# A change to a kernel

A Trainium2 kernel in Tile. Each change is traced through the code before it is run; then its result is given, and at the end why.

## The inputs

From the reference program:

~~~python
D_MODEL = 2048
BATCH = 1
SEQ = 256
DEPTH = 1
D_MIX = D_MODEL
HG_DK = 128
HG_DV = 128
HG_WIDTH = D_MIX // 2
HG_HEADS = HG_WIDTH // HG_DV
HG_QK = HG_HEADS * HG_DK
GDN_DK = 128
GDN_DV = 128
GDN_WIDTH = D_MIX - HG_WIDTH
GDN_HEADS = GDN_WIDTH // GDN_DV
GDN_QK = GDN_HEADS * GDN_DK
CONV_K = 4
CHUNK = 64
D_FF = 4 * D_MODEL
N_MOD = 6
EPS = 1e-6
HG_COLS = 2 * HG_QK + 2 * HG_WIDTH
GDN_CONV_CH = 2 * GDN_QK + GDN_WIDTH
GDN_COLS = GDN_CONV_CH + GDN_WIDTH + 2 * GDN_HEADS
IN_COLS = HG_COLS + GDN_COLS
HEAD_DIM = 64
Q_BLOCK = 128
RMS_EPS = 1e-6
MASK_VALUE = -1e30
ALIBI_MAX_EXP = 8.0
FOX_HEADS = 7
NSA_HEADS = 8
NSA_KV_GROUPS = 2
NSA_CMP_LEN = 32
NSA_CMP_STRIDE = 16
NSA_SEL_BLOCK = 64
NSA_TOP_N = 16
NSA_WINDOW = 512
NSA_FORCE_SCORE = 1e4
DIL_CONFIGS = ((128, 1), (512, 4), (2048, 16))
DIL_HEADS_PER_GROUP = 3
DIL_HEADS = DIL_HEADS_PER_GROUP * len(DIL_CONFIGS)
DIFF_HEADS = 4
DIFF_QK_DIM = 64
DIFF_V_DIM = 2 * DIFF_QK_DIM
NSA_KV = NSA_KV_GROUPS * HEAD_DIM
def setup_inputs(seed=0):
    out = dict(first_inputs(seed))
    for name, value in second_inputs(seed + 1).items():
        if name != "x":
            out[name + "_2"] = value
    return out
def setup_inputs(seed=0):
    import zlib
    import numpy as np
    out = dict(_drawn_inputs(seed))
    spreads = {}
    factors = {'post_mix_norm': 3.46,
     'pre_ffn_norm': 3.545,
     'post_ffn_norm': 3.823,
     'hg_norm': 4.441,
     'gdn_norm': 5.573,
     'ada_b_2': 2.953,
     'norm_mix_g_2': 8.0,
     'norm_ffn_g_2': 8.0,
     'fox_f_bias_2': 40.287,
     'nsa_cmp_pos_2': 7.829,
     'diff_lambda_2': 6.421,
     'diff_subln_g_2': 49.244,
     'final_norm_g_2': 21.22}
    for name, (base, spread) in spreads.items():
        noise = np.random.default_rng([zlib.crc32(name.encode()), seed]).standard_normal(out[name].shape)
        drawn = base * np.exp(spread * noise) if base else spread * noise
        out[name] = __import__('jax').numpy.asarray(drawn.astype(out[name].dtype))
    for name, factor in factors.items():
        out[name] = (out[name] * factor).astype(out[name].dtype)
    return out
~~~

## The kernel

This version passes the check below. Parts that the changes do not touch are left out, as marked.

~~~python
from collections import deque
from contextlib import ExitStack
from functools import partial
import concourse.bass as bass
import concourse.tile as tile
from concourse import mybir
from concourse._compat import with_exitstack
F32 = mybir.dt.float32
FR = mybir.dt.float32r
U8 = mybir.dt.uint8
BF = mybir.dt.bfloat16
AF = mybir.ActivationFunctionType
ALU = mybir.AluOpType
AX = mybir.AxisListType
ADD, SUB, MUL, MAX = ALU.add, ALU.subtract, ALU.mult, ALU.max
T = 256
D = 2048
# ... lines 18 to 21 left out
UK = 2
# ... lines 23 to 54 left out
        ok = (dist >= 0) & (np.arange(16)[None] < 15)
        b[:, B_CD + tl * 16:B_CD + (tl + 1) * 16] = np.where(ok, -dist, NEG)
        b[:, B_CM + tl * 16:B_CM + (tl + 1) * 16] = ok
    b[:, B_VB:B_VB + 8] = (r // 16) == np.arange(8)[None]
    return c
# ... lines 60 to 70 stand in the diff
    adas = ((I["w_ada"][0], I["b_ada"][0]), (I["ada_w_2"][0], I["ada_b_2"][0]))
    cst = I["cst"]
    def row_bcast(ap, n):
        return bass.AP(tensor=ap.tensor, offset=ap.offset, ap=[[0, 128], [1, n]])
    def opener(name, side, **kw):
        cm = tc.tile_pool(name=name, side=side, **kw)
        p = cm.__enter__()
        return p, (lambda: cm.__exit__(None, None, None))
    cp = ctx.enter_context(tc.tile_pool(name="cp", bufs=1))
    rawp = ctx.enter_context(tc.tile_pool(name="raw", bufs=1))
    hlp = ctx.enter_context(tc.tile_pool(name="hl", bufs=1))
    accp = ctx.enter_context(tc.tile_pool(name="acc", bufs=4))
    hTp = ctx.enter_context(tc.tile_pool(name="hT", bufs=1))
    oTp = ctx.enter_context(tc.tile_pool(name="oT", bufs=1))
    sm = ctx.enter_context(tc.tile_pool(name="sm", bufs=4))
    w2 = ctx.enter_context(tc.tile_pool(name="w2", bufs=4))
    psg = ctx.enter_context(tc.tile_pool(name="psg", bufs=4, space=PSUM))
# ... lines 88 to 93 left out
    ONE = {"th32", "lb0", "lb1", "lb2", "lams", "lf", "lfx", "cx", "cs", "hid", "s2", "xs"}
    def small(shape, tag):
        n = 1 if tag in ONE or tag[:2] in ("sp", "sq", "cm") else 2 if tag[-1] in "01" and tag[:2] in ("ss", "rk", "rq", "s1", "sv") else 4
        return sm.tile([128] + shape, F32, name=tag, tag=tag, bufs=n)
    def mm(o, l, r, start=True, stop=True):
        i = pe.matmul(o, l, r, start=start, stop=stop, skip_group_check=True)
        if dbg is not None and "_mark" in dbg:
# ... lines 101 to 107 stand in the diff
    slots = deque((i, hlp) for i in range(HL_BUFS))
    accs = {}
    def add_w(pieces, nk, n):
        items.append({"pieces": pieces, "nk": nk, "n": n})
        return len(items) - 1
    def add_ada(blk, v, q, kp, fin, row):
        items.append({"ada": (blk, v, q, kp), "fin": fin, "row": row})
    def dma_to(n):
        while st["d"] < min(n, len(items)) and rslots:
            it = items[st["d"]]
            st["d"] += 1
            it["rs"] = k, p = rslots.popleft()
            raw = p.tile([128, UK * 512], F32, name="raw", tag=f"raw{k}")
            it["raw"] = raw
            if "ada" in it:
                blk, vs, q, kp = it["ada"]
                c0 = vs[0] * D + q * 512
                w = adas[blk][0]
                if kp == 0:
                    for v in vs:
                        a = accp.tile([128, 512], F32, name="acc", tag="acc")
# ... lines 129 to 144 stand in the diff
            return False
        it = items[i]
        if "ada" not in it:
            if not slots:
                return False
        st["p"] += 1
        dma_to(len(items))
        if "ada" in it:
            blk, vs, q, kp = it["ada"]
            for k in range(2):
                v, kt = (vs[0], 2 * kp + k) if len(vs) == 1 else (vs[k], kp)
                a = accs[blk, v, q]
                sc = csil[:, blk * 16 + kt:blk * 16 + kt + 1]
                w = it["raw"][:, k * 512:(k + 1) * 512]
# ... lines 159 to 162 left out
            if it["fin"]:
                it["fin"]()
        else:
            n_ = it["nk"] * it["n"]
            it["slot"] = k, p = slots.popleft()
            h = p.tile([128, UK * 512], FR, name="wh", tag=f"wh{k}")
            l = p.tile([128, UK * 512], FR, name="wl", tag=f"wl{k}")
            act.activation(h[:, :n_], it["raw"][:, :n_], AF.Copy)
            (low or (pool if it.get("low") else dve)).tensor_tensor(l[:, :n_], it["raw"][:, :n_], h[:, :n_], op=SUB)
            it["h"] = h[:, :n_].rearrange("p (k n) -> p k n", k=it["nk"])
            it["l"] = l[:, :n_].rearrange("p (k n) -> p k n", k=it["nk"])
        del it["raw"]
        if it["rs"][0] < st["r"]:
            rslots.append(it["rs"])
        return True
    def prep_to(n):
        while st["p"] < n:
            assert prep()
    def more_slots(name):
        p, close = opener(name, "right", bufs=1)
        slots.extend((HL_BUFS + k, p) for k in range(2))
        st["n"] = HL_BUFS + 2
        return close
    def fewer_slots():
        st["n"] = HL_BUFS
        for s in [s for s in slots if s[0] >= HL_BUFS]:
            slots.remove(s)
    def used(i):
        del items[i]["h"], items[i]["l"]
# ... lines 192 to 198 stand in the diff
            next(q)
        except StopIteration:
            return
        pri.appendleft(q)
# ... lines 203 to 228 stand in the diff
        while (pri or fillers) and not until():
            if pri:
                pri_step()
            fill_step(True)
    def units(w, r0, nkt, c0, n):
        u = []
        for k in range(0, nkt, UK):
            ap = w[r0 + k * 128:r0 + (k + UK) * 128, c0:c0 + n].rearrange("(k p) f -> p k f", p=128)
            u.append(([(0, 128, 0, UK, 0, ap)], UK, n))
        return u
    def units_p(w, cols):
        n = sum(b - a for a, b in cols)
        u = []
        for k in range(0, KT, UK):
            ps, o = [], 0
            for a, b in cols:
                ps.append((0, 128, 0, UK, o, w[k * 128:(k + UK) * 128, a:b].rearrange("(k p) f -> p k f", p=128)))
                o += b - a
            u.append((ps, UK, n))
        return u
    class Block:
        def __init__(s, kind, us, kts, src, done, n=512, hook=None):
# ... lines 251 to 256 stand in the diff
    def banks():
        return [psg.tile([128, 512], F32, name="g", tag="g") for _ in range(2)]
    def mm_s(b, pts, it, kk, pos, ts):
        xh, xl = b.src(b.kts[pos])
        wh, wl = it["h"][:, kk], it["l"][:, kk]
# ... lines 262 to 266 left out
    def mm_t(b, pts, it, kk, pos):
        xh, xl = b.src(b.kts[pos])
# ... lines 269 to 274 left out
        for c in range(4):
            o = pts[c // 2][:, (c % 2) * 256:(c % 2) * 256 + 256]
            cs = slice(c * 128, (c + 1) * 128)
            for j, (x, w) in enumerate(((xh, wh), (xl, wh), (xh, wl))):
                mm(o, w[:, cs], x, pos == 0 and j == 0 and c % 2 == 0, last and j == 2)
    def run_units(b, pts, idx, pos):
        for i in idx:
            prep_to(i + 1)
            it = items[i]
# ... lines 284 to 295 left out
    def run(b):
        mark(b)
        pts = banks()
        run_units(b, pts, b.idx, 0)
        if b.done:
            pri.append(b.done(pts))
    def run_last(parts, done, script=()):
        script = iter(script)
        got = {}
        for t in range(2):
            for b, get, idx in parts:
                mark(b)
                if t == 0:
                    got[b] = get()
                pts = got[b]
                pos = len(b.kts) - sum(items[i]["nk"] for i in idx)
                for i in idx:
                    prep_to(i + 1)
                    for kk in range(items[i]["nk"]):
                        mm_s(b, pts, items[i], kk, pos, (t,))
# ... lines 316 to 318 left out
                        if t:
                            for f in next(script, ()):
                                f()
                        fill(not t)
                done(b, pts, t)
# ... lines 324 to 326 left out
    def run_first(b, script, last=False):
# ... lines 328 to 330 left out
        lead = min(len(slots) + sum("h" in items[i] for i in b.idx if i < st["p"]), 8)
        for idx in (b.idx[:lead], b.idx[lead:]):
            p0 = 2 * b.idx.index(idx[0]) if idx else 0
            for t in range(2):
                pos = p0
                if t and last:
                    fewer_slots()
                for i in idx:
                    prep_to(i + 1)
                    for kk in range(UK):
                        while hT["n"][t] <= pos:
                            for f in next(script):
                                f()
                        mm_s(b, pts, items[i], kk, pos, (t,))
# ... lines 345 to 348 left out
                        for f in next(script, ()):
# ... lines 350 to 352 left out
        if b.done:
            pri.append(b.done(pts))
    c0 = cp.tile([128, 384], F32, name="c0")
# ... lines 356 to 387 left out
    for blk in range(2):
        for i in range(2):
            act.dma_start(r[blk * 64 + i * 32:blk * 64 + i * 32 + 32], rview(adas[blk][1][i * 3 * D:(i * 3 + 2) * D]))
    act.dma_start(rows[2][0:96], I["gdn_conv_w"][0].rearrange("j (b p) -> (j b) p", p=128))
# ... lines 392 to 399 left out
    def first_cols():
        rslots.extend((RAW_BUFS + k, pro) for k in range(3))
        dma_to(len(items))
# ... lines 403 to 434 left out
    def col_gen(blk, v, q):
        a = accs.pop((blk, v, q))
        name = (("mix1", "ffn1"), ("mix2", "ffn2"))[blk][v // 3]
        p = mx()
        if blk == 0 and v < 2:
            for k in range(4):
                mm(p[:, k:k + 1], a[:, k * 128:(k + 1) * 128], ones[:, 0:1])
        else:
            for k in range(4):
                pe.transpose(p[:, k * 128:(k + 1) * 128], a[:, k * 128:(k + 1) * 128], ident)
            red = small([4], "red")
            junk = wt("junk")
            for k in range(4):
                act.activation(junk[:, k * 128:(k + 1) * 128], p[:, k * 128:(k + 1) * 128], AF.Copy, accum_out=red[:, k:k + 1])
            p = red
            yield
        b0 = 128 + blk * 64 + (v // 3) * 32 + (v % 3) * 16 + q * 4
        ks = slice(q * 4, q * 4 + 4)
        if v % 3 == 0:
            dve.tensor_add(AB[name][1][:, ks], p[:, 0:4], cols[:, b0:b0 + 4])
        else:
            tmp = small([4], "colt")
            dve.tensor_add(tmp, p[:, 0:4], cols[:, b0:b0 + 4])
            dve.scalar_tensor_tensor(AB[name][0][:, ks], tmp, 1.0, NORM[name][:, ks], op0=ADD, op1=MUL)
    def row_gen(blk, v, q, key, mul):
        while key not in gws:
            yield
        while not slots:
            yield
        slot = k, p = slots.popleft()
        a = accs.pop((blk, v, q))
        t = p.tile([128, UK * 512], FR, name="ah", tag=f"wh{k}")
        h, l = t[:, 0:512], t[:, 512:1024]
        act.activation(h, a, AF.Copy)
        dve.tensor_tensor(l, a, h, op=SUB)
        yield 3
        if slot[0] < st["n"]:
            slots.append(slot)
        p = mx()
        mm(p, ones_r, h, True, False)
        mm(p, ones_r, l, False, True)
        o = gws[key][:, q * 512:(q + 1) * 512]
        if mul:
            dve.tensor_tensor(o, p, o, op=MUL)
        else:
            act.activation(o, p, AF.Copy)
        gwn[key] = gwn.get(key, 0) + 1
    gwn = {}
    ADA = []
    def ada_vecs(blk, vs, key=None, mul=False):
        n = 8 * len(vs)
        for q in range(4):
            for kp in range(n):
                fin = None
                if kp == n - 1:
                    if key is None:
                        fin = lambda q=q: [add(col_gen(blk, v, q), 5) for v in vs]
                    else:
                        fin = lambda q=q: add(row_gen(blk, vs[0], q, key, mul), 5)
                ADA.append((blk, vs, q, kp, fin, key is not None))
    def rsq(dst, src, scale, n):
        dve.tensor_scalar(dst, src, scale, EPS, op0=MUL, op1=ADD)
        pool.tensor_tensor(dst, dst, mhalf[:, :n], op=ALU.pow)
    hT = {}
    def new_hT(quads=range(4)):
        if 0 in quads:
            hT["n"] = [0, 0]
        for a in "hl":
            for q in quads:
                hT[a, q] = hTp.tile([128, 4, T], FR, name=f"hT{a}{q}", tag=f"hT{a}{q}")
    def hsrc(kt):
        return hT["h", kt // 4][:, kt % 4], hT["l", kt // 4][:, kt % 4]
    def split_evac(h, l, p, scale=None, bias=None):
        sh = [128] + list(p.shape[1:])
        if scale is None:
# ... lines 510 to 519 left out
        if bias is None:
# ... lines 521 to 534 left out
    def x_step(t, c):
        cs = slice(c * 512, (c + 1) * 512)
        x, y = g["x"][:, t, cs], g["y"][:, t, cs]
        dve.scalar_tensor_tensor(x, y, r1[:, t:t + 1], x, op0=MUL, op1=ADD)
        sq = wt("sq")
        act.activation(sq, x, AF.Square, accum_out=ssp[:, t, c:c + 1])
    def x_scale(t, c):
        cs = slice(c * 512, (c + 1) * 512)
        x, y = g["x"][:, t, cs], g["y"][:, t, cs]
# ... lines 544 to 567 left out
    def turn(post, name):
# ... lines 569 to 571 left out
        sa, sb = ([[sc(t, c) for c in cs] for t in range(2)] for cs in ((0, 1), (2, 3)))
        if post:
            early = [nop, [ss(0), gl(0), pp] + [up(0, c) for c in range(4)], nop, nop, nop, nop, nop, [ss(0)],
                     sa[0], [*sb[0], pp], nop, [q(name, 0, 0)]]
            late = [[pd, ss(1), gl(1)], [q(name, 0, 1), pp], [up(1, 0), up(1, 1)], [up(1, 2), up(1, 3)], [pp], [q(name, 0, 2)],
                    [ss(1)], [*sa[1], *sb[1]], [q(name, 1, 0)], [pd], [q(name, 1, 1)], [q(name, 0, 3)], nop, [q(name, 1, 2)], nop,
                    [q(name, 1, 3)]]
        else:
            early = [nop, [ss(0), pp], nop, sa[0], [pd], sb[0], [q(name, 0, 0)], [pp], [q(name, 0, 1)], nop, nop]
            late = [[ss(1)], [pd], [*sa[1], *sb[1]], [q(name, 0, 2)], [q(name, 1, 0)], [pp], [q(name, 1, 1)],
                    [q(name, 0, 3)], nop, [q(name, 1, 2)], nop, [q(name, 1, 3)]]
        return early, late
    blocks = {}
    order = []
    def plan(key, b):
        blocks[key] = b
        order.append(key)
# ... lines 589 to 618 left out
    def ev_copy(key, n=512):
# ... lines 620 to 624 left out
    def ev_gate(key, after=None):
# ... lines 626 to 634 left out
    def ev_conv(key, part, half, after=None):
# ... lines 636 to 675 left out
        la, be = g["la"], g["beta"]
# ... lines 677 to 683 left out
        dve.tensor_scalar(be, be, 0.5, 0.5, op0=MUL, op1=ADD)
# ... lines 685 to 690 left out
    def head_out(o, p, rq, sg, wcol, dst, tl):
# ... lines 692 to 694 left out
        src = o if p is None else p
# ... lines 696 to 777 left out
        la, be, eg = g["la"][:, tl, hh], g["beta"][:, tl, hh], g["eg"][:, tl, hh]
# ... lines 779 to 921 left out
        def f():
            add(gd_gen(half, 0))
            add(gd_gen(half, 1))
# ... lines 925 to 949 left out
    def ev_y(c, first, fin=None):
# ... lines 951 to 958 left out
        act.activation(sq, o, AF.Square, accum_out=ssp[:, t, c:c + 1])
# ... lines 960 to 966 left out
        act.activation(sq, x, AF.Square, accum_out=ssp[:, t, c:c + 1])
# ... lines 968 to 996 left out
        act.activation(sq, x, AF.Square, accum_out=ssp[:, t, c:c + 1])
    def last_res0(pts):
        a, b = (mid_res(0, pts[t], t) for t in range(2))
        for _ in zip(a, b):
# ... lines 1001 to 1007 left out
        act.activation(sq, x, AF.Square, accum_out=ssp[:, t, c:c + 1])
# ... lines 1009 to 1062 left out
    def ev_T(key, scale=None, after=None):
        def ev(pts):
            g[key] = g["tp"].tile([128, 4, T], F32, name=key, tag="t4")
# ... lines 1066 to 1076 left out
    def ev_S(key, n, o=0, after=None):
# ... lines 1078 to 1126 left out
    def fox_pre():
# ... lines 1128 to 1132 left out
        dve.tensor_add(x, fv[:, :, 448:455], g["fbias"][:, None, :].to_broadcast([128, 2, 7]))
# ... lines 1134 to 1144 left out
        for pr in range(4):
            add(fox_gen(pr))
            yield
            yield
    def fox_gen(pr):
# ... lines 1150 to 1152 left out
        while not g["Sfree"]:
            yield
        slot, S = s_slot()
# ... lines 1156 to 1158 left out
        for i, h in enumerate(hs):
            b = slice(i * 64, i * 64 + 64)
            heads.append((g["qA"][b, pr], g["kB"][b, pr],
                          (ident[b, i * 64 + h:i * 64 + h + 1].to_broadcast([64, 128]), g["ncum"][b, :]), fm, 1.0))
        n = len(hs)
        scores(heads, S, nm, sums, [list(range(n))])
# ... lines 1165 to 1170 left out
        for i in range(n):
            PTs.append(transposed(S, i))
# ... lines 1173 to 1178 left out
        g["Sfree"].append(slot)
        g["fox_done"] = g.get("fox_done", 0) + 1
    def dil_gen(i0):
        cb = g["cb"]
        while not g["Sfree"]:
            yield
        slot, S = s_slot()
# ... lines 1186 to 1188 left out
        for gg in range(3):
            h = 3 * gg + i0
# ... lines 1191 to 1195 left out
            heads.append((q, k, None, cb[:, B_D0 + gg * 384:B_D0 + (gg + 1) * 384], SL9[h]))
# ... lines 1197 to 1202 left out
        for gg in range(3):
            dve.tensor_sub(e[:, gg], mn, nm[:, gg])
# ... lines 1205 to 1211 left out
        for gg in range(3):
            normalise(S, gg, f[:, gg])
        yield 3
        for gg in range(3):
            h = 3 * gg + i0
            PT = transposed(S, gg)
# ... lines 1218 to 1224 left out
        g["Sfree"].append(slot)
        g["dil_done"] = g.get("dil_done", 0) + 1
    def start_dil():
        for i in range(3):
            add(dil_gen(i))
    def cmp_pre():
        g["cx2"], g["cw1"], g["cslots"] = [], [], []
        for i in range(2):
            k, S = s_slot()
            g["cslots"].append(k)
# ... lines 1235 to 1241 stand in the diff
        for i in range(2):
# ... lines 1243 to 1251 stand in the diff
        x2, w1, slots = g["cx2"], g["cw1"], g["cslots"]
        p = mx()
        pe.transpose(p[:, 0:32], pos[0:32], ident[0:32, 0:32])
        dve.tensor_copy(posT, p[:, 0:32])
        yield
        kcT, vcb = g["kcT"], g["vcb"]
        for i in range(2):
            p = mx()
            for l in range(16):
                xx = x2[i].rearrange("p g (c s) -> p g c s", s=16)[:, :, l // 8:l // 8 + 16, 2 * l % 16]
                mm(p[0:64, 0:32].rearrange("p (g c) -> p g c", g=2), w1[i][:, l], xx, l == 0, l == 15)
            for l in range(16):
                mm(p[0:64, 32:33], w1[i][:, l], posT[:, i * 16 + l:i * 16 + l + 1], False, l == 15)
            pb, x, u, th = (small([33], f"cm{a}") for a in range(4))
            act.activation(pb[0:64], p[0:64, 0:33], AF.Copy)
            g["Sfree"].append(slots[i])
# ... lines 1268 to 1299 left out
        for t in range(2):
            p2 = [mx(), mx()]
            for h in range(8):
                b = slice((h % 2) * 64, (h % 2) * 64 + 64)
                gg = h // 4
                mm(p2[h % 2][:, h * 16:h * 16 + 16], qG[b, h // 2, t * 128:(t + 1) * 128], kcT[b, gg * 16:gg * 16 + 16])
# ... lines 1306 to 1308 left out
        mxv, sc_ = small([2, 8], "cx"), small([2, 8], "cs")
# ... lines 1310 to 1324 left out
        for j in range(4):
            add(nsa_gen(j))
            yield
            yield
    def nsa_gen(j):
        cb = g["cb"]
        al = cb[:, B_AL:B_AL + 384]
        while not g["Sfree"]:
            yield
        slot, S = s_slot()
# ... lines 1335 to 1337 left out
        gg = j // 2
        for i in range(2):
            b = slice(i * 64, i * 64 + 64)
            for br in range(2):
                k = g["kvH"][b, 2 + br] if i == gg else g["ksw"][b, br]
                heads.append((g["qG"][b, j], k, None, al, SL8[2 * j + i]))
# ... lines 1344 to 1366 left out
    def diff_gen(h):
# ... lines 1368 to 1371 left out
        slot, S = s_slot()
# ... lines 1373 to 1389 left out
        vs = slice(h * 128, (h + 1) * 128)
# ... lines 1391 to 1399 left out
        on = wt("on")
# ... lines 1401 to 1415 left out
    def blkT(key, cols, scale=None, after=None):
        plan(key, Block("T", units_p(w_in2, cols), KS, hsrc, ev_T(key, scale, after)))
    def blkS(key, cols, n, name, o=0, after=None):
# ... lines 1419 to 1432 left out
    def units_o2(kts, c):
        u = []
        cs = slice(c * 512, (c + 1) * 512)
# ... lines 1436 to 1485 left out
    for ch, nq in ((0, 4), (1, 4), (2, 3)):
# ... lines 1487 to 1490 left out
        for c in range(4):
            plan(("dn", ch, c), Block("S", units(w_d, ch * 2048, 4 * nq, c * 512, 512), list(range(4 * nq)), rsrc,
# ... lines 1493 to 1515 left out
    LOW.update({**{(n, h): 1 for n, h in (("zq",0),("zk",0),("zq",1),("zk",1),("zv",1))}, **{(n,h):2 for n,h in (("zv",0),("gg",0),("hq",1),("hf",1),("hv",1),("hg",1),("gg",1))}})
    ai = n_first
    wide = [blocks[k] for k in (("hq", 0), ("hf", 0), ("hv", 0))]
    order = [k for k in order if blocks[k] not in wide]
# ... lines 1520 to 1525 left out
    for q in range(4):
        q_end.append(len(items))
        nxt = list(q_items[q + 1]) if q < 3 else []
        for i, b in enumerate([b for b in wide for _ in range(2)]):
            b.idx.append(add_w(*b.us[2 * q + i % 2]))
            items[-1]["low"] = True
            for _ in range((0, 4, 4, 4, 2, 2)[i]):
# ... lines 1533 to 1536 left out
    for endkey, ntot in phases:
        hi = order.index(endkey) + 1
        tot = sum(len(blocks[k].us) * weight(k) for k in order[lo:hi])
        tot = tot * 0.5 if endkey[0] == "up" else tot - (3 if endkey[0] == "pA" else 0 if endkey == "fdv" else 24)
        a0, na = ai, ntot - ai
        done = 0.0
        for k in order[lo:hi]:
            b = blocks[k]
            b.idx = []
            for u in b.us:
                b.idx.append(add_w(*u))
                items[-1]["low"] = k in LOW and len(b.idx) % LOW[k] == 0
                done += weight(k)
                while ai < ntot and (ai - a0) < na * done / tot:
# ... lines 1551 to 1553 left out
    ps["m"], close_m = opener("psms", None, bufs=2, space=PSUM)
    psx, close_psx = opener("psx", None, bufs=2, space=PSUM)
    first_cols()
    x = pro.tile([128, 2, D], F32, name="x")
    act.dma_start(x, I["x"][0].rearrange("(t p) d -> p t d", p=128))
    xnT = pro.tile([128, KT, T], F32, name="xnT")
    def x_pre():
        junk = xnT.rearrange("p k t -> p (k t)")[:, 0:D]
        s2 = small([2], "xs")
        for t in range(2):
            act.activation(junk, x[:, t], AF.Square, accum_out=s2[:, t:t + 1])
# ... lines 1565 to 1572 left out
                    pe.transpose(p[:, j * 256 + t * 128:j * 256 + t * 128 + 128],
                                 x[:, t, (2 * k + j) * 128:(2 * k + j + 1) * 128], ident)
            act.activation(xnT[:, 2 * k:2 * k + 2], p.rearrange("p (a b) -> p a b", a=2), AF.Copy)
    new_hT()
    pts = [banks(), banks(), [psx.tile([128, 512], F32, name="gx", tag="gx") for _ in range(2)]]
    A, B = AB["mix1"]
    def tidy():
        while pri:
            pri_step()
        while fillers:
            fill_step(True)
    for i in range(16):
        prep_to(i + 1)
        if i == 4:
            more_cols()
        if i == 10:
            x_pre()
            xnT_gen()
    for q in range(4):
# ... lines 1592 to 1603 left out
        for b, pt in zip(wide, pts):
# ... lines 1605 to 1607 left out
            for i in b.idx[2 * q:2 * q + 2]:
                prep_to(i + 1)
                for kk in range(UK):
                    if b.kind == "S":
                        mm_s(b, pt, items[i], kk, pos, (0, 1))
                    else:
                        mm_t(b, pt, items[i], kk, pos)
# ... lines 1615 to 1617 left out
                while n < len(items) and "ada" in items[n]:
                    n += 1
                prep_to(n)
            if q == 3:
                prep()
                prep()
                for _ in b.done(pt):
# ... lines 1625 to 1632 left out
    act.dma_start(g["dtb"][:, 0:8], row_bcast(I["gdn_dt_bias"][0], 8))
    act.dma_start(g["dtb"][:, 8:16], row_bcast(I["gdn_a_log"][0], 8))
# ... lines 1635 to 1637 left out
    gpool, close_gp = opener("gp", "left", bufs=1)
    g["gp"] = gpool
    g["quads"] = 0
    def quad(i):
        if i == 3:
            t = tuple(hTp.tile([128, 4, T], FR, name=f"oq{a}", tag=f"hT{a}3") for a in "hl")
        else:
            t = tuple(oTp.tile([128, 4, T], FR, name=f"o{a}{i}", tag=f"o{a}{i}") for a in "hl")
# ... lines 1646 to 1650 left out
    g["gg"] = gpool.tile([128, 2, 512], F32, name="gg")
    while pri:
# ... lines 1653 to 1655 left out
    ps["m"], close_m = opener("psm", None, bufs=4, space=PSUM)
    for half in range(2):
        for n in ("hq", "hf", "hv", "hg", "zq", "zk", "zv", "gg"):
            if half == 0 and n in ("hq", "hf", "hv"):
                continue
            if half == 0 and n == "zq":
                run(blocks["ab"])
            if half == 1 and n == "hq":
                drain(lambda: g.get("hg_done") == 0)
            if half == 1 and n == "zq":
                drain(lambda: g.get(("gd_done", 0)) == 2)
            run(blocks[n, half])
    while pri:
        pri_step()
    drain(lambda: g.get("hg_done") == 1)
    close_hp()
    yp, close_y = opener("yp", "right", bufs=1)
    g["y"] = yp.tile([128, 2, D], F32, name="y")
    g["gw"] = yp.tile([128, D], F32, name="gw")
    def new_gw(key, norm):
        gwn.pop(key, None)
        if norm is not None:
            act.dma_start(g["gw"], row_bcast(I[norm][0], D))
        gws[key] = g["gw"]
    new_gw("gt_m", "post_mix_norm")
    for c in range(4):
        run(blocks["oA", c])
    drain(lambda: g.get(("gd_done", 1)) == 2)
    while pri:
# ... lines 1685 to 1687 left out
    xp, close_x = opener("xp", "right", bufs=1)
    g["x"] = xp.tile([128, 2, D], F32, name="xres")
    act.dma_start(g["x"], I["x"][0].rearrange("(t p) d -> p t d", p=128))
    drain(lambda: gwn.get("gt_m") == 4)
    run(blocks["oB", 0])
    new_hT(range(3))
    close_more = more_slots("hl2")
    early, late = turn(True, "ffn1")
    def done_o(b, pts, t):
        c = [blocks["oB", c] for c in range(4)].index(b)
        ev_y_t(c, False, fin_norm, pts[t], t)
    run_last([(blocks["oB", c], mbanks if c == 1 else banks, blocks["oB", c].idx) for c in (1, 2, 3)], done_o, early)
    new_hT((3,))
    rp, close_r = opener("rp", "left", bufs=1)
    g["rp"] = rp
    for ch in range(4):
        for q in range(4):
            if (ch, q) == (0, 0):
                run_first(blocks["f1", 0, 0], late)
                new_gw("gt_f", "post_ffn_norm")
            else:
                run(blocks["f1", ch, q])
        while pri:
            pri_step()
        for c in range(4):
            if ch == 3 and c == 0:
                drain(lambda: gwn.get("gt_f") == 4)
            if (ch, c) != (3, 3):
                run(blocks["f2", ch, c])
    early, late = turn(True, "mix2")
# ... lines 1718 to 1724 stand in the diff
        ev_y_t(3, False, fin_norm, pts[t], t)
    new_hT()
    b = blocks["f2", 3, 3]
    pts = banks()
    run_units(b, pts, b.idx[:2], 0)
    run_last([(b, lambda: pts, b.idx[2:])], done_f, early)
    close_r()
    cpool, close_cp = opener("cbp", "left", bufs=1)
# ... lines 1733 to 1736 left out
    run_first(blocks["fv"], late, True)
# ... lines 1738 to 1740 left out
    tpool, close_tp = opener("tp", "left", bufs=6)
    g["tp"] = tpool
    ppool, close_pp = opener("pp", "left", bufs=1)
    g["pp"] = ppool
    g["Sfree"] = [0, 1, 2]
    mp, close_mp = opener("mp2", "left", bufs=1)
# ... lines 1747 to 1750 left out
    g["fbias"] = mp.tile([128, 7], F32, name="fbias")
    g["gates"] = mp.tile([128, 2, 24], F32, name="gates")
    g["kcT"] = mp.tile([128, 32], F32, name="kcT")
    g["ksw"] = mp.tile([128, 2, T], F32, name="ksw")
    g["vcb"] = mp.tile([128, 8, 64], F32, name="vcb")
    g["PcT"] = mp.tile([128, T], F32, name="PcT")
# ... lines 1757 to 1770 stand in the diff
    dve.tensor_reduce(lams, lamp, axis=AX.X, op=ADD)
    act.activation(lams, lams, AF.Exp)
    dve.tensor_sub(g["nlam"], lams[:, 1:2], lams[:, 0:1])
    dve.tensor_scalar(g["nlam"], g["nlam"], -(0.8 - 0.6), None, op0=ADD)
    for i in range(3):
        oT[i] = tuple(oTp.tile([128, 4, T], FR, name=f"o2{a}{i}", tag=f"o{a}{i}") for a in "hl")
    cmp_pre()
    for n in ("qG", "kvH", "sv", "qA", "kB", "qC", "kD", "dv0", "dv1"):
        run(blocks[n])
    drain(lambda: g.get("nsa_done") == 4)
    run(blocks["qE"])
    run(blocks["kF"])
    drain(lambda: g.get("fox_done") == 4)
    g["fdv"] = cpool.tile([128, 2, 512], F32, name="fdv", tag="v4")
    run(blocks["fdv"])
    while pri:
        pri_step()
    oT[3] = tuple(hTp.tile([128, 4, T], FR, name=f"oq2{a}", tag=f"hT{a}3") for a in "hl")
    drain(lambda: g.get("dil_done") == 3)
# ... lines 1790 to 1792 left out
    yp, close_y = opener("yp2", "right", bufs=1)
# ... lines 1794 to 1796 left out
    for c in range(4):
        run(blocks["pA", c])
        while pri and c == 3:
            pri_step()
        if c == 3:
            add(pre_mul(2))
    add(pre_mul(3))
    drain(lambda: g.get("diff_done") == 4)
    while pri:
# ... lines 1806 to 1809 left out
    xp, close_x = opener("xp2", "right", bufs=1)
    g["x"] = xp.tile([128, 2, D], F32, name="xres2")
    for t in range(2):
        pool.dma_start(g["x"][:, t], xd[t * 128:(t + 1) * 128, :])
    drain()
    pri.append(pre_add())
    b = blocks["pB", 0]
    pts = banks()
    run_units(b, pts, b.idx, 0)
    pri.append(last_res0(pts))
    new_hT(range(3))
    close_more = more_slots("hl3")
    early, late = turn(False, "ffn2")
    def done_p(b, pts, t):
        c = [blocks["pB", c] for c in range(4)].index(b)
        if c == 1:
            pri.append(mid_res(1, pts[t], t))
# ... lines 1827 to 1830 left out
    run_last([(blocks["pB", c], mbanks if c == 1 else banks, blocks["pB", c].idx) for c in (1, 2, 3)], done_p, early)
    new_hT((3,))
    rp, close_r = opener("rp2", "left", bufs=1)
# ... lines 1834 to 1836 left out
    for ch, nq in ((0, 4), (1, 4), (2, 3)):
        for q in range(nq):
            if (ch, q) == (0, 0):
                run_first(blocks["ga", 0, 0], late)
            else:
                run(blocks["ga", ch, q])
            run(blocks["up", ch, q])
        while pri:
            pri_step()
        for c in range(4):
            if ch == 2 and c == 0:
                drain(lambda: gwn.get("g2") == 4)
            if (ch, c) != (2, 3):
                run(blocks["dn", ch, c])
    x = g["x"]
    ov = out[0].rearrange("(t p) d -> p t d", p=128)
    fin = rp.tile([128, D], F32, name="fing", tag="sg2")
    act.dma_start(fin, row_bcast(I["final_norm_g_2"], D))
    def pre_out():
        yield from pre_res((3,))
        for c in range(3):
            for t in range(2):
                cs = slice(c * 512, (c + 1) * 512)
                pool.tensor_tensor(x[:, t, cs], x[:, t, cs], fin[:, cs], op=MUL)
                yield
    def done_d(b, pts, t):
        last_res(3, pts[t], t)
        dve.tensor_mul(x[:, t, 1536:], x[:, t, 1536:], fin[:, 1536:])
        ssum(t)
        for c in (0, 1, 2, 3):
            cs = slice(c * 512, (c + 1) * 512)
            if c % 2:
# ... lines 1869 to 1875 stand in the diff
    run_units(b, pts, b.idx[:2], 0)
    run_last([(b, lambda: pts, b.idx[2:])], done_d)
    close_more()
    close_r()
    close_x()
    close_y()
    close_m()
_INS = ['x', 'c', 'w_ada', 'b_ada', 'pre_mix_norm', 'post_mix_norm', 'pre_ffn_norm', 'post_ffn_norm', 'w_in',
        'hg_lb_logits', 'hg_norm', 'gdn_conv_w', 'gdn_a_log', 'gdn_dt_bias', 'gdn_norm', 'w_out', 'w_ff1', 'w_ff2',
        'c_2', 'ada_w_2', 'ada_b_2', 'norm_mix_g_2', 'norm_ffn_g_2', 'w_in_2', 'fox_f_bias_2', 'nsa_cmp_w1_2',
        'nsa_cmp_w2_2', 'nsa_cmp_pos_2', 'diff_lambda_2', 'diff_subln_g_2', 'w_out_2', 'ffn_w_gate_2',
        'ffn_w_up_2', 'ffn_w_down_2', 'final_norm_g_2']
_OUTS = [((1, 256, 2048), 'float32')]
def kernel(**inputs):
# ... lines 1890 to 1896 left out
    for name in _INS + ["cst"]:
        a = _consts() if name == "cst" else _np.ascontiguousarray(inputs[name])
        arrays[f"in_{name}_dram"] = a
        args[name] = nc.dram_tensor(f"in_{name}_dram", a.shape, _mybir.dt.from_np(a.dtype), kind="ExternalInput").ap()
    outs = [nc.dram_tensor(f"out_{i}_dram", s, _mybir.dt.from_np(_np.dtype(d)), kind="ExternalOutput").ap()
            for i, (s, d) in enumerate(_OUTS)]
    with _tile.TileContext(nc) as tc:
        two_blocks(tc, args, outs[0])
    r = _run(nc, [arrays], core_ids=[0])
    return r.results[0]["out_0_dram"]
~~~

## The check

Each version is built for the chip and then run in the instruction-level simulator with its race detector on. The run must end, and the outputs must be finite and agree with the reference within bounds. A version can fail by a data race, a semaphore race, a deadlock, NaN or inf, wrong values, a read of memory that it has not written, or a refusal by the build. The simulator fills memory that was never written with NaN and refuses most reads of bytes that still belong to an earlier tile. Tile gives a tile its slot at its first write; tiles of one tag take their slots in the order in which the code first writes them, while other ready work may be reordered; a deadlock over slots is found when the kernel is built.

## Change 1, to the kernel above

~~~diff
--- before.py
+++ after.py
@@ -60,11 +60,97 @@
 def _slopes(n):
     import numpy as np
     return [float(v) for v in np.asarray(2.0 ** (-8.0 * np.arange(1, n + 1) / n), np.float32)]
+class _Clock:
+    def __init__(s):
+        s.t = {"pe": 0.0, "dve": 0.0, "act": 0.0, "pool": 0.0, "dma": 0.0}
+        s.wr, s.rd, s.keys, s.count = {}, {}, {}, {}
+        s.end = 0.0
+    def key(s, ap):
+        t = ap.tensor
+        n = t.name
+        k = s.keys.get(n)
+        if k is None:
+            tag = getattr(t, "tag", None)
+            if tag is None:
+                k = n
+            else:
+                bufs = t.bufs or t.tag_meta.bufs
+                c = s.count.get(tag, 0)
+                s.count[tag] = c + 1
+                k = (tag, c % bufs)
+                if n != k:
+                    f = max(s.rd.get(k, 0.0), s.wr.get(k, (0.0, ""))[0])
+                    s.rd[k] = f
+            s.keys[n] = k
+        return k
+    def cost(s, eng, op, out, ins):
+        n = 1
+        for x in (out if op != "tensor_reduce" and op != "activation" else ins[0]).shape[1:]:
+            n *= x
+        if eng == "pe":
+            if op == "transpose":
+                return max(n, 128) * 0.417e-3 * 2
+            if ins[0].dtype == FR:
+                return n * 0.417e-3 * (1 if n >= 256 else 4) + 2.5e-3
+            return 4 * 0.417e-3 * max(n, 128)
+        if eng == "dve":
+            if op == "tensor_scalar" and all(x.space != bass.MemoryType.PSUM for x in ins):
+                return n * 0.521e-3 + 0.07
+            return n * 1.042e-3 + 0.07 + (0.06 if op == "scalar_tensor_tensor" else 0.0)
+        if eng == "act":
+            return n * 0.833e-3 + 0.1
+        if op == "tensor_tensor":
+            return n * 2.2e-3 + 0.1
+        return n * 1.5e-3 + 0.1
+    def run(s, eng, op, out, ins, accs):
+        outs = [s.key(o) for o in [out] + accs]
+        inks = [s.key(i) for i in ins]
+        if op == "dma_start":
+            n = 4
+            for x in out.shape:
+                n *= x
+            q = "dma"
+            d = n / 340e3
+        else:
+            q = eng
+            d = s.cost(eng, op, out, ins)
+            if accs:
+                d += 0.1
+        start = s.t[q]
+        for k in inks + outs:
+            w = s.wr.get(k)
+            if w:
+                start = max(start, w[0] + (0.0 if eng == "pe" == w[1] else 0.06 if w[1] == q else 0.13))
+        for k in outs:
+            start = max(start, s.rd.get(k, 0.0))
+        e = start + d
+        s.t[q] = e
+        done = e + (2.0 if q == "dma" else 0.0)
+        for k in inks:
+            s.rd[k] = max(s.rd.get(k, 0.0), done)
+        for k in outs:
+            s.wr[k] = (done, q)
+        if q != "pe":
+            s.end = max(s.end, done)
+class _Eng:
+    def __init__(s, clk, name, eng):
+        s.clk, s.name, s.eng = clk, name, eng
+    def __getattr__(s, op):
+        f = getattr(s.eng, op)
+        def call(out, *a, **kw):
+            r = f(out, *a, **kw)
+            acc = [v for k, v in kw.items() if k == "accum_out" and v is not None]
+            ins = [v for v in list(a) + [v for k, v in kw.items() if k != "accum_out"] if hasattr(v, "tensor")]
+            s.clk.run(s.name, op, out, ins, acc)
+            return r
+        return call
 @with_exitstack
 def two_blocks(ctx, tc, I, out, dbg=None):
     nc = tc.nc
     PSUM = bass.MemoryType.PSUM
-    pe, dve, act, pool = nc.tensor, nc.vector, nc.scalar, nc.gpsimd
+    clk = _Clock()
+    pe, dve, act, pool, sync = (_Eng(clk, n, e) for n, e in (
+        ("pe", nc.tensor), ("dve", nc.vector), ("act", nc.scalar), ("pool", nc.gpsimd), ("sync", nc.sync)))
     w_in, w_out, w_ff1, w_ff2 = (I[n][0] for n in ("w_in", "w_out", "w_ff1", "w_ff2"))
     w_in2, w_out2 = I["w_in_2"][0], I["w_out_2"][0]
     w_g, w_u, w_d = (I[n][0] for n in ("ffn_w_gate_2", "ffn_w_up_2", "ffn_w_down_2"))
@@ -101,7 +187,7 @@
             dbg["_marks"].append((dbg.pop("_mark"), str(getattr(i, "ins", i).name)))
     def dump(name, ap):
         if dbg and name in dbg:
-            nc.sync.dma_start(dbg[name], ap)
+            sync.dma_start(dbg[name], ap)
     items = []
     st = {"d": 0, "p": 0, "n": HL_BUFS, "r": RAW_BUFS + 3}
     rslots = deque((i, rawp) for i in range(RAW_BUFS))
@@ -129,16 +215,16 @@
                         accs[blk, v, q] = a
                         if it["row"]:
                             pool.memset(a, 0.0)
-                            nc.sync.dma_start(a[0:1, :], adas[blk][1][c0:c0 + 512].rearrange("(o n) -> o n", o=1))
+                            sync.dma_start(a[0:1, :], adas[blk][1][c0:c0 + 512].rearrange("(o n) -> o n", o=1))
                 if len(vs) == 1:
                     src = w[kp * 256:(kp + 1) * 256, c0:c0 + 512].rearrange("(k p) n -> p k n", p=128)
                 else:
                     src = w[kp * 128:(kp + 1) * 128, vs[0] * D:(vs[1] + 1) * D].rearrange("p (v n) -> p v n", v=2)[:, :, q * 512:(q + 1) * 512]
-                nc.sync.dma_start(raw.rearrange("p (k n) -> p k n", k=2), src)
+                sync.dma_start(raw.rearrange("p (k n) -> p k n", k=2), src)
             else:
                 v = raw[:, :it["nk"] * it["n"]].rearrange("p (k n) -> p k n", k=it["nk"])
                 for p0, p1, k0, k1, o, ap in it["pieces"]:
-                    nc.sync.dma_start(v[p0:p1, k0:k1, o:o + ap.shape[-1]], ap)
+                    sync.dma_start(v[p0:p1, k0:k1, o:o + ap.shape[-1]], ap)
     def prep(low=None):
         i = st["p"]
         if i >= len(items):
@@ -192,7 +278,7 @@
         if items[i]["slot"][0] < st["n"]:
             slots.append(items[i]["slot"])
     pri, fillers = deque(), []
-    now, credit, rate, gap = [0], [0.0], [1.0], [2]
+    lag = [0.0, 4.0, 4.0]
     def pri_step():
         q = pri.popleft()
         try:
@@ -203,26 +289,26 @@
     def fill_step(force=False):
         k = None
         for i, (at, q) in enumerate(fillers):
-            if (force or at <= now[0]) and (k is None or at < fillers[k][0]):
+            if (force or at <= clk.t["pe"] + lag[0]) and (k is None or at < fillers[k][0]):
                 k = i
         if k is None:
             return False
         at, q = fillers.pop(k)
+        clk.end = 0.0
         try:
-            n = next(q)
+            next(q)
         except StopIteration:
             return True
-        fillers.append((max(now[0], at) + (n or gap[0]), q))
+        fillers.append((clk.end if clk.end else max(at, clk.t["pe"]) + 0.3, q))
         return True
     def add(q, late=0):
-        fillers.append((now[0] + late, q))
+        fillers.append((clk.t["pe"] + late, q))
     def fill(more=True):
-        now[0] += 1
         if pri:
             pri_step()
-        credit[0] = min(credit[0] + rate[0], 3.0)
-        while credit[0] >= 1.0 and fill_step():
-            credit[0] -= 1.0
+        for _ in range(2):
+            if clk.t["dve"] - clk.t["pe"] > lag[1] or clk.t["act"] - clk.t["pe"] > lag[2] or not fill_step():
+                break
         if more:
             prep()
     def drain(until=lambda: False):
@@ -251,6 +337,7 @@
             s.kind, s.us, s.kts, s.src, s.done, s.n, s.hook = kind, us, kts, src, done, n, hook
     def mark(b):
         if dbg is not None:
+            dbg.setdefault("_est", []).append(([k for k in blocks if blocks[k] is b][0], dict(clk.t)))
             dbg["_mark"] = [k for k in blocks if blocks[k] is b][0]
     def mbanks():
         return [mx(), mx()]
@@ -1235,7 +1322,7 @@
             x2, w1 = S[:, 0:544].rearrange("p (g t) -> p g t", g=2), S[:, 544:1568].rearrange("p (l e) -> p l e", l=16)
             g["cx2"].append(x2)
             g["cw1"].append(w1)
-            nc.sync.dma_start(w1, I["nsa_cmp_w1_2"][0, i].rearrange("(l p) e -> p l e", p=128))
+            sync.dma_start(w1, I["nsa_cmp_w1_2"][0, i].rearrange("(l p) e -> p l e", p=128))
             pool.memset(x2[:, :, 255:272], 0.0)
     def cmp_mid():
         H = g["kvH"]
@@ -1243,9 +1330,9 @@
             x2 = g["cx2"][i]
             for gg in range(2):
                 b = slice(gg * 64, gg * 64 + 64)
-                nc.sync.dma_start(x2[0:64, gg, 0:256], H[b, i, :])
-                nc.sync.dma_start(x2[64:128, gg, 0:255], H[b, i, 1:256])
-                nc.sync.dma_start(g["ksw"][64 - gg * 64:128 - gg * 64, i], H[b, 2 + i])
+                sync.dma_start(x2[0:64, gg, 0:256], H[b, i, :])
+                sync.dma_start(x2[64:128, gg, 0:255], H[b, i, 1:256])
+                sync.dma_start(g["ksw"][64 - gg * 64:128 - gg * 64, i], H[b, 2 + i])
     def cmp_gen():
         cb = g["cb"]
         w2t, pos, posT = g["cw2"], g["cpos"], g["cposT"]
@@ -1718,7 +1805,7 @@
     dram = ctx.enter_context(tc.tile_pool(name="xd", bufs=1, space=bass.MemoryType.DRAM))
     xd = dram.tile([T, D], F32, name="xspill")
     def spill(t):
-        nc.sync.dma_start(xd[t * 128:(t + 1) * 128, :], g["x"][:, t])
+        sync.dma_start(xd[t * 128:(t + 1) * 128, :], g["x"][:, t])
     late[1].append(partial(spill, 0))
     late[6].append(partial(spill, 1))
     def done_f(b, pts, t):
@@ -1757,14 +1844,14 @@
     g["cw2"] = mp.tile([128, 128], F32, name="cw2")
     g["cpos"] = mp.tile([128, 128], F32, name="cpos")
     g["cposT"] = mp.tile([128, 32], F32, name="cposT")
-    nc.sync.dma_start(g["fbias"], row_bcast(I["fox_f_bias_2"][0], 7))
+    sync.dma_start(g["fbias"], row_bcast(I["fox_f_bias_2"][0], 7))
     for i in range(2):
-        nc.sync.dma_start(g["cw2"][0:64, i * 64:(i + 1) * 64], I["nsa_cmp_w2_2"][0, i])
-    nc.sync.dma_start(g["cpos"][0:32], I["nsa_cmp_pos_2"][0].rearrange("i (a l) d -> (i a) (l d)", l=2))
+        sync.dma_start(g["cw2"][0:64, i * 64:(i + 1) * 64], I["nsa_cmp_w2_2"][0, i])
+    sync.dma_start(g["cpos"][0:32], I["nsa_cmp_pos_2"][0].rearrange("i (a l) d -> (i a) (l d)", l=2))
     lam = wt("lam")
     lamp = lam[:, 256:384].rearrange("p (a d) -> p a d", a=2)
     lam = lam[:, 0:256]
-    nc.sync.dma_start(lam, row_bcast(I["diff_lambda_2"][0], 256))
+    sync.dma_start(lam, row_bcast(I["diff_lambda_2"][0], 256))
     lam4 = lam.rearrange("p (a b d) -> p a b d", a=2, b=2)
     lams = small([2], "lams")
     dve.tensor_tensor(lamp, lam4[:, :, 0], lam4[:, :, 1], op=MUL)
@@ -1869,7 +1956,7 @@
                 act.activation(x[:, t, cs], x[:, t, cs], AF.Copy, scale=r1[:, t:t + 1])
             else:
                 dve.tensor_scalar(x[:, t, cs], x[:, t, cs], r1[:, t:t + 1], None, op0=MUL)
-            (nc.sync if c % 2 else act).dma_start(ov[:, t, cs], x[:, t, cs])
+            (sync if c % 2 else act).dma_start(ov[:, t, cs], x[:, t, cs])
     b = blocks["dn", 2, 3]
     pri.append(pre_out())
     pts = banks()
~~~

### Trace

1. Hunks in order.
- `_Clock` and `_Eng` are new: Python bookkeeping of estimated engine times, keyed by tensor name or `(tag, c % bufs)`. They allocate no memory.
- `pe, dve, act, pool, sync` become `_Eng` proxies around `nc.tensor`, `nc.vector`, `nc.scalar`, `nc.gpsimd`, `nc.sync`.
- Printed `nc.sync.dma_start` calls become `sync.dma_start`, with the same operands and queue. They touch dump, the accumulator bias row, raw weights, `w1`, `x2`, `ksw`, `xd`, `fbias`, `cw2`, `cpos`, `lam` and the output.
- `now, credit, rate, gap` go and `lag = [0.0, 4.0, 4.0]` arrives.
- `fill_step`, `add` and `fill` now pace fillers by `clk`.
- `mark` stores an estimate when `dbg` is set.

2. Does the proxy forward each call unchanged? `f = getattr(s.eng, op)` and `r = f(out, *a, **kw)` pass the same arguments, and `return r` keeps the instruction handle that `mm` uses in `getattr(i, "ins", i).name`. `__getattr__` runs only for absent names; an engine method called `clk`, `name`, `eng` or `s` would be shadowed, but no printed line calls one. Operands, engines and memories of every forwarded instruction are therefore as before.

3. Can `run` raise on a printed call?
- `pe.matmul(o, l, r, start=..)`: `ins=[l, r]`; `ins[0].dtype == FR` picks a formula.
- `act.activation(h, a, AF.Copy)`: `ins[0]=a`, and its shape is read. With `accum_out` the destination goes to `acc` and is excluded from `ins`.
- `pool.memset(a, 0.0)`: `ins=[]`; the op is neither `tensor_reduce` nor `activation`, so `out.shape` is used and `ins[0]` stays untouched.
- `dve.tensor_reduce(lams, lamp, axis=.., op=ADD)`: `ins[0]=lamp`.
- `dma_start(out, in)`: the branch multiplies `out.shape`; queue `"dma"` exists in `s.t`. A proxy named `"sync"` has no entry in `s.t`, but only `dma_start` is printed on it, so `q` is always `"dma"` there.

The attributes `.tensor`, `.name`, `.bufs` and `.tag_meta` belong to the library. The kernel itself uses `ap.tensor` only in `row_bcast`, on DRAM inputs; the printed lines do not show the attributes of a tile handle. The fallback `t.bufs or t.tag_meta.bufs` shows distinct handling of two cases. No failure is shown here.

4. Are removed names still read? `now`, `credit`, `rate` and `gap` have their printed uses in `fill_step`, `add` and `fill`, all rewritten. Left-out lines could set `rate[0]`; that cannot be settled from the print.

5. Do the keys matter to the machine? Two handles sharing a name would only merge their entries in `s.wr` and `s.rd`. `if n != k` compares a string with a tuple, so it is always true; the branch sets `s.rd[k]` to the later of the previous read and write. This is estimation only, and no semaphore or address derives from it. Semaphores still come from Tile's recorded accesses, so a data race or semaphore race has no source in this text.

6. The real effect is the order of emission. By hand: `fill()` runs one `pri_step`, then at most two `fill_step`s. Each is skipped if `dve - pe > 4` or `act - pe > 4`. First trip with empty fillers: `k` is None, returns False, break, then `prep()`. A middle trip with a `row_gen` added at `pe + 5`: it is skipped until `clk.t["pe"]` reaches that value. A full S unit gives 2 × 2 × 3 = 12 matmuls of 512 × 0.417e-3 + 0.0025 = 0.216, about 2.6 per unit, so it becomes eligible after about two units. Formerly it became eligible after five fill calls. The scale is similar.

7. Does a waiting generator spin for ever in `drain`? A step that issues nothing leaves `clk.end` at 0.0, so the new time is `max(at, pe) + 0.3`. Forced selection takes the smallest time, so a waiter climbs past any other generator after finitely many steps. The last trip ends at `StopIteration` and removes the entry. A step that issues only PE work also leaves `end` at zero and takes the same 0.3. There is no livelock unless every remaining generator waits on something outside the drain, and that is a condition the old version had as well.

8. Can fillers starve, and does anything need them? If loads are slow, `act` is pushed to DMA completion plus 2.0, while prepared units run several slots ahead, so `act - pe > 4` may hold for a while. The consumers guard themselves: `drain(lambda: gwn.get("gt_m") == 4)` before `oB 0`, the `gt_f` and `g2` drains, `hg_done`, `gd_done`, `nsa_done`, `fox_done`, `dil_done`, `diff_done`, and the full `drain()` before `pB`. Force ignores both times and lags. The `v4` tile for `fdv` follows the `fox_done` drain, and the block `qE` follows `nsa_done`.

9. One group has no flag of its own: `col_gen` writes `AB["ffn1"]` and `AB["mix2"]`, and the `turn` steps read them. A delayed `col_gen` would let the read be emitted before the write. Forced drains choose the smallest time, so column work added earlier than the gate rows runs first. The order of `ada_vecs` calls and the phase ends are left out; the risk stays open but is not demonstrated.

10. Slot deadlock: if several `col_gen`s pile up, each first step may run before any second step. `red` has 4 buffers, so a fifth waits for the first one's reader. That reader is a `dve.tensor_add` of `p[:, 0:4]`, which depends on `red` and `cols` and, where `v % 3` is not 0, `colt`, not on the fifth `red`. Its PSUM tile is finished with before the yield. No cycle forms through these data dependencies alone. For attention, `Sfree` has three slots, so at most three such generators are active under any pacing.

11. `assert prep()` needs a slot. `row_gen` pops one and holds it over `yield 3`. The value 3 is now ignored, and the return time is `clk.end`, the DVE split's end, roughly one unit away in PE time. At most four rows per key exist, and a key waits in `gws`. `run_first` reckons with up to 8 units at once through `min(.., 8)`. While some slot remains for units, PE time moves and the gate opens again. `HL_BUFS` is left out, so exhaustion cannot be shown.

12. Any PSUM held across yields by left-out generators (`gd_gen`, `diff_gen`) could meet a new interleaving. Their bodies are not printed, so no cycle can be named.

13. Weighing: every instruction keeps its operands; only emission order moves, and explicit drains fence most products. The riskiest new access is the `turn` read of `AB` after a delayed `col_gen`, closed only partly by the smallest-time choice in `at < fillers[k][0]` under force. Behind a pass, the likeliest failure is a slot deadlock at build, then an early read of `AB`. The forecast is that this version should pass.

Verdict before the run: it passes the check (chance of passing: 64 in 100).

### Result

The version deadlocked.

~~~text
DeadlockException: Deadlock detected!
Tile acc_4683 (needed by I-4684, InstMemset from kernel.py::141) is waiting for a slot of tag 'acc' (without tag= or offset=, a tile's tag is its name) of pool 'acc' (bufs=4); all of that tag's slots are held by acc_3635, acc_3636, acc_4160, acc_4365.
If the tiles on a line above must be live at the same time, raise bufs= for their tag or give some of them another tag.
  line 1990, in kernel: with _tile.TileContext(nc) as tc:
~~~

## Trying a fix

The message says that `acc_4683`, first written by memset I-4684, needs a fifth slot of tag `acc`, whose four (`bufs=4`) are held by `acc_3635`, `acc_3636`, `acc_4160` and `acc_4365`. `dma_to` creates these tiles ahead of need. Their last reads stand in the first steps of `col_gen` and `row_gen`, which also pop `accs`. Items still advance in `prep`, while the changed `fill` stops every filler once `act` or `dve` leads `pe` by 4.0. A pair, likely awaiting its `col_gen`s, and two singles make four, and the next row makes five. The repair must emit finished readers before a new accumulator. `dma_to` is the place, since all slots are taken there. Each reader runs to its end, so `row_gen` returns its weight slot before `prep` pops one. `turn`, whose steps read `AB`, has the same reliance on pacing.

~~~diff
--- before.py
+++ after.py
@@ -194,4 +194,18 @@
     slots = deque((i, hlp) for i in range(HL_BUFS))
     accs = {}
+    readers = []
+    def add_reader(q):
+        readers.append(q)
+        add(q, 5)
+    def settle(n):
+        for f in [f for f in fillers if f[1] in readers]:
+            if len(accs) + n <= 4:
+                break
+            m = len(accs)
+            next(f[1], None)
+            if len(accs) < m:
+                fillers.remove(f)
+                for _ in f[1]:
+                    pass
     def add_w(pieces, nk, n):
         items.append({"pieces": pieces, "nk": nk, "n": n})
@@ -211,4 +225,5 @@
                 w = adas[blk][0]
                 if kp == 0:
+                    settle(len(vs))
                     for v in vs:
                         a = accp.tile([128, 512], F32, name="acc", tag="acc")
@@ -576,7 +591,7 @@
                 if kp == n - 1:
                     if key is None:
-                        fin = lambda q=q: [add(col_gen(blk, v, q), 5) for v in vs]
+                        fin = lambda q=q: [add_reader(col_gen(blk, v, q)) for v in vs]
                     else:
-                        fin = lambda q=q: add(row_gen(blk, vs[0], q, key, mul), 5)
+                        fin = lambda q=q: add_reader(row_gen(blk, vs[0], q, key, mul))
                 ADA.append((blk, vs, q, kp, fin, key is not None))
     def rsq(dst, src, scale, n):
@@ -654,4 +669,5 @@
         hT["n"][t] = qd * 4 + 4
     def turn(post, name):
+        settle(5)
         ss, up, sc, gl, q = (partial(partial, f) for f in (ssum, x_step, x_scale, gate_last, hT_quad))
         pp, pd = partial(prep, pool), prep
~~~

Finished accumulators are read before a fifth is created, whatever the estimated clocks say. The helper cannot spin, because a waiting `row_gen` is stepped only once per call. Rows whose key is not yet in `gws`, or for which no weight slot is free, can still hold accumulators, as before the change. The new order also adds PSUM use inside `prep`. A later deadlock from another starved generator could have been hidden, so success is only moderately likely. Chance of passing: 57 in 100.

The patched version passed the check.

The run confirms that emitting pending `col_gen` and `row_gen` reads before a new accumulator removes the deadlock; the patched version was not run on a chip. The patch cures the fault, and gives up the estimated pacing of those readers where `settle` steps them. No run tested `settle(5)` in `turn` alone, and that the `turn` steps read `AB` rests on left-out lines. `dma_to` still goes on when a waiting `row_gen` frees nothing. The try says that all slots are taken in `dma_to`; the tiles are made and counted in `accs` there, but a slot is given at the first write, and only the row accumulators have a printed first write there, the memset.

## Why change 1 failed

The rule is that a tile's buffer comes free only after its last use, so those reads must be able to run before the write that needs the buffer. Here the writer is `dma_to`, which asks nothing about `accs`, and the releasing reads follow `accs.pop`. Before the change a reader's time was counted in `fill` calls, and each `fill` call, which might also prepare an item, advanced that count and earned credit for fillers. That tied reading to loading in part, since `prep_to` prepares items outside `fill`, and without a check on the number of live accumulators.

On a chip. The build stops while the instructions are being ordered, so no program exists and nothing reaches a chip.

The trace in hindsight. Step 8 went wrong. It asked "Can fillers starve, and does anything need them?" and rested on "The consumers guard themselves". Only readers of finished results were counted; the producer of the next accumulator was not. The printed `accp` line gives the pool four buffers, and with two-vector items each `q` takes two of them, so two pairs whose readers are late fill it.

Step 10 counted four `red` buffers but never the four `acc` buffers that the same generators release. Step 6 called the scale "similar" from one PE estimate; it named the lag gate but did not carry it into that comparison. Step 2 has a small slip without effect: `s` is only the parameter name in `_Eng`, so it shadows no engine method. Step 11 treated the `wh` slots alone, though `row_gen` also keeps its `accs` entry while `key not in gws` or `not slots`.

Step 9's doubt, a late `col_gen` against `turn`, is a separate matter. The patched version steps the generators already pending at the start of `turn`, and not those added later, but neither the printed code nor the runs show whether that read was early in the version that deadlocked. Step 13 did name a slot deadlock at build as the likeliest failure.

To carry over. When a change re-paces deferred generators, list each pool buffer that they release and check that, whenever all `bufs` buffers of a tag are held, the last reads that free one can run before the write of the next tile of that tag.
